# A change to a kernel

A Trainium2 kernel in Tile. Each change is traced through the code before it is run; then its result is given, and at the end why.

## The inputs

From the reference program:

~~~python
D_MODEL = 1024
BATCH = 1
SEQ = 512
DEPTH = 2
SSD_HEADS = 8
SSD_HEAD_DIM = 64
SSD_INNER = SSD_HEADS * SSD_HEAD_DIM
SSD_GROUPS = 2
SSD_STATE = 64
SSD_CONV = 5
SSD_CHUNK = 128
SSD_CONV_CH = SSD_INNER + 2 * SSD_GROUPS * SSD_STATE
S5_GROUP_CH = 16
S5_GROUPS = 24
S5_WIDTH = S5_GROUPS * S5_GROUP_CH
S5_STATE = 64
S5_MAX_RE = -1e-4
RET_HEADS = 8
RET_HEAD_DIM = 64
RET_WIDTH = RET_HEADS * RET_HEAD_DIM
RET_CHUNK = 128
ROPE_BASE = 10000.0
N_BRANCH = 3
D_FF = 2816
EPS = 1e-6
IN_PROJ_SIZES = (SSD_INNER, SSD_CONV_CH, 2 * SSD_HEADS, S5_WIDTH,
                 RET_WIDTH, RET_WIDTH, RET_WIDTH, RET_WIDTH, N_BRANCH * D_MODEL)
D_IN_PROJ = sum(IN_PROJ_SIZES)
kernel_name = 'hybrid_ssd_s5_retention_macaron_encoder'
~~~

The reference program's inputs, by name, type and shape:

~~~text
x: float32 [1, 512, 1024]
ffn1_norm: float32 [2, 1024]
ffn1_w_gate: float32 [2, 1024, 2816]
ffn1_w_up: float32 [2, 1024, 2816]
ffn1_w_down: float32 [2, 2816, 1024]
mix_norm: float32 [2, 1024]
w_in: float32 [2, 1024, 6800]
b_gate: float32 [2, 3072]
ssd_conv_w: float32 [2, 5, 768]
ssd_conv_b: float32 [2, 768]
ssd_dt_bias: float32 [2, 2, 8]
ssd_a_log: float32 [2, 2, 8]
ssd_d: float32 [2, 8]
ssd_norm: float32 [2, 512]
w_br_ssd: float32 [2, 512, 1024]
s5_lam_re: float32 [2, 2, 24, 64]
s5_lam_im: float32 [2, 2, 24, 64]
s5_log_step: float32 [2, 2, 24]
s5_b_re: float32 [2, 24, 64, 16]
s5_b_im: float32 [2, 24, 64, 16]
s5_c_re: float32 [2, 2, 24, 16, 64]
s5_c_im: float32 [2, 2, 24, 16, 64]
s5_d: float32 [2, 24, 16]
s5_glu_wv: float32 [2, 384, 384]
s5_glu_wg: float32 [2, 384, 384]
w_br_s5: float32 [2, 384, 1024]
ret_norm: float32 [2, 512]
w_br_ret: float32 [2, 512, 1024]
w_out: float32 [2, 1024, 1024]
ffn2_norm: float32 [2, 1024]
ffn2_w_gate: float32 [2, 1024, 2816]
ffn2_w_up: float32 [2, 1024, 2816]
ffn2_w_down: float32 [2, 2816, 1024]
final_norm: float32 [1024]
~~~

## The kernel

This version passes the check below. Parts that the changes do not touch are left out, as marked.

~~~python
import math
from contextlib import ExitStack
import numpy as np
import concourse.bass as bass
import concourse.tile as tile
from concourse import mybir
from concourse._compat import with_exitstack
F32 = mybir.dt.float32
F32R = mybir.dt.float32r
I32 = mybir.dt.int32
AF = mybir.ActivationFunctionType
ALU = mybir.AluOpType
AX = mybir.AxisListType
PSUM = bass.MemoryType.PSUM
P = 128
D = 1024
KD = D // P
S = 512
NT = S // P
FF = 2816
EPS = 1e-6
# ... lines 22 to 28 stand in the diff
NC = S // CH
C_ID, C_UI, C_LS, C_LI, C_US = 0, 128, 256, 384, 512
C_COS = 640
C_SIN = C_COS + 128
C_KD = C_SIN + 128
C_GAM = C_KD + 16
C_E16 = C_GAM + 8
C_N = C_E16 + 16
# ... lines 37 to 62 left out
M_MI, M_MO, M_MT, M_CF, M_RT, M_N = 0, 1024, 2048, 2560, 2816, 3328
V_N1, V_MX, V_N2, V_FN, V_BG, V_CB = 0, 16, 32, 48, 56, 104
W_CW, W_S5D = 0, 60
class Core:
    def __init__(self, ctx, tc, consts):
        self.tc, self.nc = tc, tc.nc
        nc = self.nc
        self.c1 = ctx.enter_context(tc.tile_pool(name="c1", bufs=1))
        self.wp = ctx.enter_context(tc.tile_pool(name="wp", bufs=3))
        self.tp = ctx.enter_context(tc.tile_pool(name="tp", bufs=2))
        self.ps = ctx.enter_context(tc.tile_pool(name="ps", bufs=4, space=PSUM))
        self.dr = ctx.enter_context(tc.tile_pool(name="dr", bufs=2, space=bass.MemoryType.DRAM))
# ... lines 75 to 87 left out
        self.hh = [None] * KD
        self.hl = [None] * KD
        self.x = [self.c1.tile([P, S], F32, name=f"x{k}") for k in range(KD)]
        self.nmh = self.c1.tile([P, 64], F32, name="nmh")
        nc.vector.memset(self.nmh, -0.5)
    def bank(self, tag="mm"):
        return self.ps.tile([P, 512], F32, tag=tag, name=f"ps_{tag}", bufs=3 if tag == "mm" else 5)
    def wload(self, src, nk, n):
        nc = self.nc
        st = self.wp.tile([P, 1024], F32, tag="wst", name="wst")
        sv = st[:, :nk * n]
        nc.sync.dma_start(sv.rearrange("p (k n) -> p k n", k=nk), src.rearrange("(k p) n -> p k n", p=P))
        hi = self.wp.tile([P, 1024], F32R, tag="whi", name="whi")
        lo = self.wp.tile([P, 1024], F32R, tag="wlo", name="wlo")
        nc.scalar.activation(hi[:, :nk * n], sv, AF.Copy)
        nc.vector.tensor_tensor(lo[:, :nk * n], sv, hi[:, :nk * n].bitcast(F32), ALU.subtract)
        return (hi[:, :nk * n].rearrange("p (k n) -> p k n", k=nk),
                lo[:, :nk * n].rearrange("p (k n) -> p k n", k=nk))
    def mm3(self, out, lh, ll, rh, rl, first, last):
        mm = self.nc.tensor.matmul
        mm(out, lh, rh, start=first, stop=False)
        mm(out, lh, rl, start=False, stop=False)
        mm(out, ll, rh, start=False, stop=last)
    def split(self, hi, lo, src, eng=None):
        self.nc.scalar.activation(hi, src, AF.Copy)
        (eng or self.nc.vector).tensor_tensor(lo, src, hi.bitcast(F32), ALU.subtract)
    def norm_k(self, k, gcol):
        nc = self.nc
        x = self.x[k]
        self.hh[k] = self.c1.tile([P, S], F32R, tag=f"hh{k}", name=f"hh{k}")
        self.hl[k] = self.c1.tile([P, S], F32R, tag=f"hl{k}", name=f"hl{k}")
# ... lines 119 to 128 left out
    def norm_fin(self):
# ... lines 130 to 133 left out
        pb = self.bank("sm")
# ... lines 135 to 147 left out
        self.rbc = self.c1.tile([P, S], F32, tag="rbc", name="rbc")
        nc.vector.tensor_copy(self.rbc, pr)
    def ffn(self, ap, wg, wu, wd, after, side=iter(())):
        nc = self.nc
        blocks = ((0, 10), (10, 22))
        for bi, (m0, m1) in enumerate(blocks):
# ... lines 154 to 177 left out
            nk = (m1 - m0) // 2
            for d in range(KD):
                pd = self.bank()
                for q in range(2):
                    r0 = (m0 + q * nk) * P
                    wh, wl = self.wload(wd[r0:r0 + nk * P, d * P:(d + 1) * P], nk, P)
# ... lines 184 to 191 left out
        with self.tc.high_priority(offset=-LAG):
            next(side, None)
    def load_x(self, x, ap):
# ... lines 195 to 200 left out
        for k in range(KD):
            pb = self.bank("sm")
# ... lines 203 to 205 left out
    def load_vecs(self, i):
# ... lines 207 to 224 left out
        for v, o, n in ((v1, self.vec, 116), (v2, self.vec2, 76)):
            pb = self.bank("sm")
# ... lines 227 to 230 left out
    def store_out(self, out, ap):
# ... lines 232 to 235 left out
        for t in range(NT):
            o = ap.tile([P, D], F32, tag="o", name="o", bufs=2)
            for h in range(2):
                pb = self.bank("sm")
# ... lines 240 to 243 left out
    def proj_td(self, w, c0, n):
# ... lines 245 to 247 left out
        nk = min(KD, 1024 // n)
        ws = [self.wload(w[kc * P:(kc + nk) * P, c0:c0 + n], nk, n) for kc in range(0, KD, nk)]
        for t in range(NT):
            tc_ = slice(t * P, (t + 1) * P)
            for k in range(KD):
                wh, wl = ws[k // nk]
# ... lines 254 to 256 left out
    def proj_dt(self, w, c0):
        pb = self.bank()
        wh, wl = self.wload(w[:, c0:c0 + P], KD, P)
        for k in range(KD):
            self.mm3(pb, wh[:, k], wl[:, k], self.hh[k], self.hl[k], k == 0, k == KD - 1)
        return pb
# ... lines 263 to 266 left out
    def bc(self, ap, shape):
        return ap.to_broadcast(shape)
    def retention(self, w, L, bh, bl, mid=lambda: None):
        nc = self.nc
        con = self.con
        with self.tc.tile_pool(name="ret", bufs=2) as rp:
            for hg in range(2):
# ... lines 274 to 286 left out
                for t in range(NT):
                    kr = self.rotary(rp, kv[t], t)
                    kd = rp.tile([P, 4, 2, 64], F32, tag="kd", name="kd", bufs=1)
                    dec = con[:, C_KD + 8 * hg:C_KD + 8 * hg + 8].rearrange("p (h d) -> p h d", d=2)
                    nc.vector.tensor_tensor(kd, self.bc(kr.rearrange("p (h e) -> p h e", h=4).unsqueeze(2), [P, 4, 2, 64]),
                                            self.bc(dec.unsqueeze(3), [P, 4, 2, 64]), ALU.mult)
                    pb = self.bank("sm")
# ... lines 294 to 302 left out
                st = rp.tile([P, NT, 256], F32, tag="st", name="st", bufs=1)
# ... lines 304 to 317 left out
                for t in range(NT):
                    tc_ = slice(t * P, (t + 1) * P)
# ... lines 320 to 328 left out
                    for h in range(4):
                        o = 64 * (h % 2)
                        nc.tensor.matmul(psc[h % 2][:, (h // 2) * P:(h // 2 + 1) * P], kT[o:o + 64, h // 2, tc_],
# ... lines 332 to 337 left out
                    py = self.bank("sm")
                    for h in range(4):
                        hs = slice(h * 64, (h + 1) * 64)
                        nc.tensor.matmul(py[:, hs], pm[:, h * P:(h + 1) * P], v[:, t, hs], start=True, stop=False)
                        nc.tensor.matmul(py[:, hs], qdT[:, h * P:(h + 1) * P], st[:, t, hs], start=False, stop=True)
                    y2 = rp.tile([P, 256], F32, tag="y2", name="y2")
                    nc.scalar.activation(y2, py[:, :256], AF.Square)
                    ss = rp.tile([P, 4], F32, tag="ss", name="ss")
                    nc.vector.tensor_reduce(ss, y2.rearrange("p (h e) -> p h e", h=4), AX.X, ALU.add)
                    nc.vector.tensor_scalar(ss, ss, 1.0 / 64, EPS, ALU.mult, ALU.add)
                    rs = rp.tile([P, 4], F32, tag="rs", name="rs")
                    nc.gpsimd.tensor_tensor(rs, ss, self.nmh[:, :4], ALU.pow)
                    y = rp.tile([P, 256], F32, tag="y", name="y")
                    nc.vector.tensor_tensor(y.rearrange("p (h e) -> p h e", h=4),
                                            py[:, :256].rearrange("p (h e) -> p h e", h=4),
                                            self.bc(rs.unsqueeze(2), [P, 4, 64]), ALU.mult)
                    nc.gpsimd.tensor_tensor(y, y, sg[:, t], ALU.mult)
                    self.to_branch(y, 2, bh[2 * hg:], bl[2 * hg:], t, 68 + 4 * L + 2 * hg)
    def rotary(self, rp, pv, t, twice=False):
        nc = self.nc
        raw = rp.tile([P, 4, 2, 32], F32, tag="raw", name="raw")
        nc.scalar.activation(raw.rearrange("p h a e -> p (h a e)"), pv, AF.Copy, scale=self.rtd[:, t:t + 1])
        m = rp.tile([P, 2, 4, 32], F32, tag="rotm", name="rotm")
        c = rp.tile([P, 2, 4, 32], F32, tag="rotc", name="rotc")
        cs = self.bc(self.con[:, C_COS + 32 * t:C_COS + 32 * t + 32].unsqueeze(1), [P, 4, 32])
        sn = self.bc(self.con[:, C_SIN + 32 * t:C_SIN + 32 * t + 32].unsqueeze(1), [P, 4, 32])
# ... lines 364 to 368 left out
        for a, op in ((0, ALU.subtract), (1, ALU.add)):
            nc.vector.tensor_tensor(o[:, :, :, a], self.bc(c[:, a].unsqueeze(2), [P, 4, w, 32]),
                                    self.bc(m[:, a].unsqueeze(2), [P, 4, w, 32]), op)
        return o.rearrange("p h w a e -> p (h w a e)")
    def to_branch(self, y, n, bh, bl, t, gcol):
        nc = self.nc
        pb = self.bank("sm")
        for j in range(n):
            nc.tensor.transpose(pb[:, j * P:(j + 1) * P], y[:, j * P:(j + 1) * P], self.id)
        for j in range(n):
            g = self.vec2[:, gcol + j:gcol + j + 1]
            src, hi = pb[:, j * P:(j + 1) * P], bh[j][:, t * P:(t + 1) * P]
            nc.scalar.activation(hi, src, AF.Copy, scale=g)
            nc.vector.scalar_tensor_tensor(bl[j][:, t * P:(t + 1) * P], src, g, hi.bitcast(F32), ALU.mult, ALU.subtract)
# ... lines 383 to 401 left out
    def softplus(self, pool, x, n, tag):
# ... lines 403 to 410 left out
        v.tensor_tensor(e, e, d, ALU.mult)
        v.tensor_tensor(d, e, e, ALU.mult)
        s = pool.tile([P, n], F32, tag=tag + "s", name="sp_s")
        v.tensor_scalar(s, d, 1.0 / 17.0, None, ALU.mult)
        for f in (15.0, 13.0, 11.0, 9.0, 7.0, 5.0, 3.0):
            v.scalar_tensor_tensor(s, s, 1.0 / f, d, ALU.add, ALU.mult)
        v.scalar_tensor_tensor(s, s, 1.0, e, ALU.add, ALU.mult)
# ... lines 418 to 424 stand in the diff
        ui, li = con[:, C_UI:C_UI + P], con[:, C_LI:C_LI + P]
        with self.tc.tile_pool(name="ssd", bufs=1) as sp:
            dtb = self.row_bc(sp, i["ssd_dt_bias"][L].rearrange("d h -> (d h)"), 16, "dtb")
            alb = self.row_bc(sp, i["ssd_a_log"][L].rearrange("d h -> (d h)"), 16, "alb")
            dsk = self.row_bc(sp, i["ssd_d"][L], 8, "dsk")
            wst = sp.tile([P, KD, 16], F32, name="dtw")
            nc.sync.dma_start(wst, w[:, DT0:DT0 + 16].rearrange("(k p) n -> p k n", p=P))
            wdt = sp.tile([P, KD, 32], F32R, name="dtw2")
            self.split(wdt[:, :, 0:16], wdt[:, :, 16:32], wst)
            pdt = self.bank("sm")
            for k in range(KD):
                nc.tensor.matmul(pdt[:32], wdt[:, k], self.hh[k], start=k == 0, stop=False)
                nc.tensor.matmul(pdt[:16], wdt[:, k, 0:16], self.hl[k], start=False, stop=k == KD - 1)
            dts = sp.tile([32, S], F32, tag="y", name="dts", bufs=3)
            nc.scalar.activation(dts, pdt[:32], AF.Copy)
            ptd = self.bank("sm")
# ... lines 441 to 451 left out
            nc.vector.scalar_tensor_tensor(da, dt.rearrange("p (t d) -> p t d", d=16), -1.0,
                                           self.bc(a.unsqueeze(1), [P, NT, 16]), ALU.mult, ALU.mult)
# ... lines 454 to 457 left out
            pd = self.bank("sm")
            daf = da.rearrange("p t d -> p (t d)")
            for j, m in enumerate((con[:, C_LS:C_LS + P], con[:, C_US:C_US + P], ui, li, self.ones)):
                nc.tensor.matmul(pd[:, 64 * j:64 * j + 64], m, daf, start=True, stop=True)
            dec = sp.tile([P, 5, NT, 2, 8], F32, name="dec")
            nc.scalar.activation(dec.rearrange("p j t d h -> p (j t d h)"), pd[:, :320], AF.Exp)
            dt4 = dt.rearrange("p (t d h) -> p t d h", d=2, h=8)
            wds = sp.tile([P, NT, 2, 8], F32, name="wds")
            tot = sp.tile([P, NT, 2, 4], F32, name="tot")
            for d in range(2):
# ... lines 468 to 480 stand in the diff
                acc = sp.tile([P, S], F32, tag="y", name="cacc", bufs=3)
                wc = [self.vec2[:, W_CW + 30 * L + 6 * j + c:W_CW + 30 * L + 6 * j + c + 1] for j in range(5)]
                nc.scalar.activation(acc, pad[:, 0:S], AF.Copy, scale=wc[0])
                for j in range(1, 5):
                    nc.vector.scalar_tensor_tensor(acc, pad[:, j:j + S], wc[j], acc, ALU.mult, ALU.add)
                o = bT if c == 4 else cT if c == 5 else acc
                nc.scalar.activation(o, acc, AF.Silu, bias=self.vec[:, V_CB + 6 * L + c:V_CB + 6 * L + c + 1])
                if c < 5:
                    pt = self.bank("sm")
                    for t in range(NT):
# ... lines 491 to 501 stand in the diff
                    for g in range(2):
                        nc.tensor.matmul(pst[64 * g:64 * g + 64, :256], btd[:, t, 64 * g:64 * g + 64],
# ... lines 504 to 514 stand in the diff
                for t in range(NT):
# ... lines 516 to 521 stand in the diff
                                     start=True, stop=True)
                gm = sp.tile([P, 2, 2, P], F32, tag="gm", name="gm")
                for g in range(2):
                    for d, m in ((0, ui), (1, li)):
# ... lines 526 to 580 stand in the diff
                yield from self.s5_params(i, L, keep, sp, sd)
            pet, pot, bb, ct, m8, cd = self.s5k
            with self.tc.tile_pool(name="s5q", bufs=1) as bp:
                for b in range(NB):
                    yield from self.s5_mats(L, b, bp, m8, pet, pot, bb, ct, cd, sd)
    def s5_params(self, i, L, keep, sp, sd):
        nc = self.nc
        v = nc.vector
        tt, ts_, stt = v.tensor_tensor, v.tensor_scalar, v.scalar_tensor_tensor
        n = GRP
# ... lines 591 to 593 left out
        for nm in ("s5_lam_re", "s5_lam_im"):
            raw = sp.tile([n, 2, 64], F32, tag="lraw", name="lraw", bufs=2)
            nc.scalar.dma_start(raw, i[nm][L].rearrange("d g p -> g d p"))
            pb = self.bank("sm")
            nc.tensor.transpose(pb[:, :n], raw.rearrange("g d p -> g (d p)"), self.id[:n, :n])
            o = new(nm)
            v.tensor_copy(o, pb[:, :n])
            lam.append(o)
# ... lines 602 to 635 left out
        hs = new("hs")
        nc.scalar.activation(u[:, 0], nr_, AF.Sin, bias=hp)
        nc.scalar.activation(u[:, 1], r, AF.Sin)
        nc.scalar.activation(hs, r, AF.Sin, scale=0.5)
        nr = new("nr")
        tt(nr, em, u[:, 0], ALU.mult)
        tt(hs, hs, hs, ALU.mult)
        stt(nr, hs, -2.0, nr, ALU.mult, ALU.add)
# ... lines 644 to 648 left out
        den, t1, t2 = new("den"), new("t1"), new("t2")
# ... lines 650 to 656 left out
        tt(t2, lbi, li, ALU.mult)
        tt(t1, t1, t2, ALU.add)
        tt(cf[:, 0], t1, den, ALU.mult)
        tt(t1, lbi, lr, ALU.mult)
        tt(t2, nr, li, ALU.mult)
        tt(t1, t1, t2, ALU.subtract)
# ... lines 663 to 673 left out
        def pair(t, *ix):
            return t[(slice(None), 0) + ix], t[(slice(None), 1) + ix]
        for a0, a1, b in ((1, 2, 1), (1, 3, 2), (1, 5, 4)):
            bb = pair(pw, slice(b, b + 1))
            m = a1 - a0
            cmul(pair(pw, slice(a0 + b, a1 + b)), pair(pw, slice(a0, a1)),
                 tuple(self.bc(q, [P, m, n]) for q in bb), [m, n], v, f"cm{m}")
# ... lines 681 to 685 left out
        gp = nc.gpsimd
        with self.tc.tile_pool(name="s5r", bufs=1) as rp:
            rt = rp.tile([P, 2, n, NC], F32, tag="rt", name="rt")
# ... lines 689 to 693 left out
            gp.memset(rt[:, 0, :, 0:1], 1.0)
            gp.memset(rt[:, 1, :, 0:1], 0.0)
            half = 1
            while half < NC:
                step_ = n if half < 32 else n // 2
                for q0 in range(0, n, step_):
                    q = slice(q0, q0 + step_)
                    bb = tuple(self.bc(e[:, q].unsqueeze(2), [P, step_, half]) for e in pair(base))
                    cmul(pair(rt, q, slice(half, 2 * half)), pair(rt, q, slice(0, half)), bb,
                         [step_, half], gp, "cmr", rp)
                    if half >= 4:
                        yield
                if 2 * half < NC:
                    nb = sp.tile([P, 2, n], F32, tag="ubr", name="ubr", bufs=2)
                    cmul(pair(nb), pair(base), pair(base), [n], gp, "cmur")
                    base = nb
                half *= 2
            for q0 in range(0, n, n // 4):
                q = slice(q0, q0 + n // 4)
                n2 = rp.tile([P, n // 4, NC], F32, tag="cmr", name="n2")
                n3 = rp.tile([P, n // 4, NC], F32, tag="cmrz", name="n3")
                gp.tensor_tensor(n2, rt[:, 0, q], rt[:, 0, q], ALU.mult)
                gp.tensor_tensor(n3, rt[:, 1, q], rt[:, 1, q], ALU.mult)
                gp.tensor_tensor(n2, n2, n3, ALU.add)
                v.tensor_scalar(n2, n2, -0.5, 1.5, ALU.mult, ALU.add)
                gp.tensor_tensor(rt[:, 0, q], rt[:, 0, q], n2, ALU.mult)
                gp.tensor_tensor(rt[:, 1, q], rt[:, 1, q], n2, ALU.mult)
                yield
            for b in range(NB):
                nc.sync.dma_start(sd[b, :, M_RT:M_RT + 512].rearrange("p (r g c) -> p r g c", r=2, g=GB),
# ... lines 724 to 734 left out
        with self.tc.tile_pool(name="s5c", bufs=1) as qp:
            bb = keep.tile([P, 2, n, 16], F32, tag="bb", name="bb")
            braw = qp.tile([P, 2, n, 16], F32, tag="braw", name="braw")
            for ri, nm in enumerate(("s5_b_re", "s5_b_im")):
                for d in range(2):
                    nc.scalar.dma_start(braw[64 * d:64 * d + 64, ri], i[nm][L].rearrange("g p i -> p g i"))
            cmul(pair(bb), pair(braw), tuple(self.bc(q.unsqueeze(2), [P, n, 16]) for q in pair(cf)), [n, 16], v, "cmb", qp)
            ct = keep.tile([P, 2, n * 16], F32, tag="ct", name="ct")
            for ri, nm in enumerate(("s5_c_re", "s5_c_im")):
                craw = qp.tile([P, 3, 2, 64], F32, tag="craw", name="craw")
                for d in range(2):
                    nc.scalar.dma_start(craw[:, :, d], i[nm][L, d].rearrange("(b g) o p -> (g o) b p", b=3))
                pb = self.bank("sm")
                for b in range(3):
                    nc.tensor.transpose(pb[:, b * P:(b + 1) * P], craw[:, b].rearrange("x d p -> x (d p)"), self.id)
                nc.scalar.activation(ct[:, ri], pb[:, :384], AF.Copy, scale=1.0 if ri == 0 else -1.0)
        cd = keep.tile([P, 2, GB * 80], F32, name="cd")
# ... lines 752 to 777 stand in the diff
                for g in range(GB):
                    p0 = 64 * (b % 2) + 16 * g
                    nc.sync.dma_start(yt[p0:p0 + 16, b // 2],
                                      yd[b, :, g * NC:(g + 1) * NC].rearrange("(t o) c -> o t c", o=16))
            yh = sp.tile([P, 3, S], F32R, name="yh")
            yl = sp.tile([P, 3, S], F32R, name="yl")
            for k in range(3):
                self.split(yh[:, k], yl[:, k], yt[:, k].rearrange("p s c -> p (s c)"))
            for m in range(3):
                pp = []
                for nm in ("s5_glu_wg", "s5_glu_wv"):
                    wh, wl = self.wload(i[nm][L][:, m * P:(m + 1) * P], 3, P)
                    pb = self.bank()
                    for k in range(3):
                        self.mm3(pb, wh[:, k], wl[:, k], yh[:, k], yl[:, k], k == 0, k == 2)
                    pp.append(pb)
                sg = sp.tile([P, S], F32, tag="sg", name="sg")
                nc.scalar.activation(sg, pp[0], AF.Tanh, scale=0.5)
                o = sp.tile([P, S], F32, tag="go", name="go")
                v.scalar_tensor_tensor(o.rearrange("p (c s) -> p s c", s=CH), sg.rearrange("p (s c) -> p s c", s=CH),
                                       1.0, pp[1].rearrange("p (s c) -> p s c", s=CH), ALU.add, ALU.mult)
                nc.scalar.activation(bh[m], o, AF.Copy, scale=0.5)
                v.scalar_tensor_tensor(bl[m], o, 0.5, bh[m].bitcast(F32), ALU.mult, ALU.subtract)
    def s5_mats(self, L, b, sp, m8, pet, pot, bb, ct, cd, sd):
        nc = self.nc
        v, gp = nc.vector, nc.gpsimd
        gs = slice(GB * b, GB * b + GB)
        def outer(dst, a, c, shape, sub, tag):
            t = sp.tile([P] + shape, F32, tag=tag, name="ot")
            gp.tensor_tensor(t, a[1], c[1], ALU.mult)
# ... lines 808 to 811 left out
        pr, pi = (self.bc(pet[:, ri, gs].unsqueeze(3), [P] + sh) for ri in range(2))
        br, bi = (self.bc(bb[:, ri, gs].unsqueeze(2), [P] + sh) for ri in range(2))
        outer(xe[:, 0], (pr, pi), (br, bi), sh, True, "ot")
        outer(xe[:, 1], (pr, pi), (bi, br), sh, False, "ot")
        cv = ct.rearrange("p r (g o) -> p r g o", o=16)
        for ri in range(2):
            gp.tensor_copy(cd[:, ri].rearrange("p (g x) -> p g x", x=80)[:, :, 0:16], cv[:, ri, gs])
        mat = sp.tile([P, M_RT], F32, tag="mat", name="mat")
        mi = mat[:, M_MI:M_MI + 1024].rearrange("p (r g d x) -> p r g d x", r=2, g=GB, d=2)
        mo = mat[:, M_MO:M_MO + 1024].rearrange("p (r g t o) -> p r g t o", r=2, g=GB, t=CH)
        mt = mat[:, M_MT:M_MT + 512].rearrange("p (g t o) -> p g t o", g=GB, t=CH)
        cf = mat[:, M_CF:M_CF + 256].rearrange("p (g c) -> p g c", g=GB)
        yield
        pm = [self.bank("sm"), self.bank("sm")]
        for ri in range(2):
            for g in range(GB):
                for d in range(2):
                    c0 = (ri * GB + g) * 64
                    ds_ = slice(64 * d, 64 * d + 64)
# ... lines 831 to 835 left out
        pk = self.bank("sm")
# ... lines 837 to 843 left out
        v.scalar_tensor_tensor(kt[:, 7], self.con[:64, C_E16:C_E16 + 16], self.s5d[:, NB * L + b:NB * L + b + 1],
                               kt[:, 7], ALU.mult, ALU.add)
        pw = self.bank("sm")
        for t in range(CH):
# ... lines 848 to 850 left out
        nc.scalar.activation(mt.rearrange("p g t o -> p t g o"), pw.rearrange("p (t g o) -> p t g o", t=CH, g=GB), AF.Copy)
        sh2 = [GB, CH, 16]
        pr, pi = (self.bc(pot[:, ri, gs].unsqueeze(3), [P] + sh2) for ri in range(2))
        cr, cn = (self.bc(cv[:, ri, gs].unsqueeze(2), [P] + sh2) for ri in range(2))
        outer(mo[:, 0], (pr, pi), (cr, cn), sh2, False, "ot")
        outer(mo[:, 1], (pr, pi), (cn, cr), sh2, True, "ot")
        gp.tensor_copy(cf, self.bc(m8[:, gs].unsqueeze(2), [P, GB, NC]))
        gp.memset(cf[:, :, 0:1], 0.0)
        nc.sync.dma_start(sd[b, :, :M_RT], mat)
    def s5_block(self, b, sp, uc, sd, yd):
# ... lines 861 to 867 stand in the diff
        mt = mat[:, M_MT:M_MT + 512].rearrange("p (g t) -> p g t", g=GB)
        cf = mat[:, M_CF:M_CF + 256]
        rt = mat[:, M_RT:M_RT + 512].rearrange("p (r g c) -> p r g c", r=2, g=GB)
        pS = self.bank("sm")
        for ri in range(2):
            for g in range(GB):
                c0 = (ri * GB + g) * NC
# ... lines 875 to 882 stand in the diff
            for ri in range(2):
                src = s4[ds_, ri] if d == 0 else s4[ds_, ri, :, ::-1]
                v.tensor_tensor(za[ds_, ri], src, rt[ds_, 0], ALU.mult)
                v.tensor_tensor(zb[ds_, ri], src, rt[ds_, 1], ALU.mult)
        gp.tensor_tensor(z[:, 0], za[:, 0], zb[:, 1], ALU.add)
        gp.tensor_tensor(z[:, 1], za[:, 1], zb[:, 0], ALU.subtract)
        it = sp.tile([P, 2, GB, NC], F32, tag="it", name="it")
# ... lines 890 to 897 stand in the diff
        h = sp.tile([P, 2, GB, NC], F32, tag="z", name="h", bufs=2)
        gp.memset(h[0:64, :, :, 0:1], 0.0)
        gp.memset(h[64:128, :, :, NC - 1:NC], 0.0)
        for ri, op in ((0, ALU.subtract), (1, ALU.add)):
            v.tensor_tensor(h[0:64, ri, :, 1:NC], za[0:64, ri, :, 0:NC - 1], zb[0:64, 1 - ri, :, 0:NC - 1], op)
            v.tensor_tensor(h[64:128, ri, :, 0:NC - 1], za[64:128, ri, :, NC - 2::-1], zb[64:128, 1 - ri, :, NC - 2::-1], op)
        py = self.bank("sm")
        for g in range(GB):
            o = py[:, g * NC:(g + 1) * NC]
            nc.tensor.matmul(o, mt[:, g], uc[:, GB * b + g], start=True, stop=False)
# ... lines 908 to 910 left out
        nc.scalar.activation(yg, py[:, :n], AF.Gelu_apprx_tanh)
        nc.sync.dma_start(yd[b], yg)
    def gates(self, i, L, mp):
        nc = self.nc
        for b in range(3):
            for m in range(KD):
                pg = self.proj_dt(i["w_in"][L], GATE0 + b * D + m * P)
                gt = mp.tile([P, S], F32, tag="gate", name="gate", bufs=NGATE)
                nc.vector.tensor_tensor(gt, pg, self.rbc, ALU.mult)
# ... lines 920 to 928 stand in the diff
            for k in range(nk):
                self.mm3(py, wh[:, k], wl[:, k], bh[k], bl[k], k == 0, k == nk - 1)
            if b == 0:
                nc.vector.scalar_tensor_tensor(mixed[m], gt, 1.0, py, ALU.add, ALU.mult)
            else:
                nc.vector.scalar_tensor_tensor(gt, gt, 1.0, py, ALU.add, ALU.mult)
                nc.gpsimd.tensor_tensor(mixed[m], mixed[m], gt, ALU.add)
            if last is not None:
# ... lines 937 to 974 stand in the diff
    c.load_vecs(i)
    with tc.tile_pool(name="xin", bufs=1) as ap:
        c.load_x(i["x"], ap)
    for k in range(KD):
        c.norm_k(k, V_N1)
    c.norm_fin()
    for L in range(2):
        sd = c.dr.tile([NB, P, M_N], F32, tag="sd", name="sd")
        with tc.tile_pool(name="ffa", bufs=1) as ap:
            side = c.s5_prep(i, L, sd)
# ... lines 985 to 989 left out
        c.mixer(i, L, lambda d: c.norm_k(d, V_N2 + 8 * L), sd)
        c.norm_fin()
        with tc.tile_pool(name="ffb", bufs=1) as ap:
# ... lines 993 to 995 left out
    with tc.tile_pool(name="op", bufs=1) as ap:
        c.store_out(out, ap)
_INS = ['x', 'ffn1_norm', 'ffn1_w_gate', 'ffn1_w_up', 'ffn1_w_down', 'mix_norm', 'w_in', 'b_gate',
        'ssd_conv_w', 'ssd_conv_b', 'ssd_dt_bias', 'ssd_a_log', 'ssd_d', 'ssd_norm', 'w_br_ssd',
        's5_lam_re', 's5_lam_im', 's5_log_step', 's5_b_re', 's5_b_im', 's5_c_re', 's5_c_im', 's5_d',
        's5_glu_wv', 's5_glu_wg', 'w_br_s5', 'ret_norm', 'w_br_ret', 'w_out',
        'ffn2_norm', 'ffn2_w_gate', 'ffn2_w_up', 'ffn2_w_down', 'final_norm']
def kernel(**inputs):
    import concourse.bacc as bacc
    from concourse.bass_utils import run_bass_kernel_spmd
    nc = bacc.Bacc("TRN2", target_bir_lowering=False, num_devices=1)
    arrays, aps = {}, {}
    for name in _INS:
        a = np.ascontiguousarray(inputs[name])
        arrays[f"in_{name}"] = a
        aps[name] = nc.dram_tensor(f"in_{name}", a.shape, mybir.dt.from_np(a.dtype), kind="ExternalInput").ap()
# ... lines 1012 to 1018 stand in the diff
~~~

## The check

Each version is built for the chip and then run in the instruction-level simulator with its race detector on. The run must end, and the outputs must be finite and agree with the reference within bounds. A version can fail by a data race, a semaphore race, a deadlock, NaN or inf, wrong values, a read of memory that it has not written, or a refusal by the build. The simulator fills memory that was never written with NaN and refuses most reads of bytes that still belong to an earlier tile. Tile gives a tile its slot at its first write; tiles of one tag take their slots in the order in which the code first writes them, while other ready work may be reordered; a deadlock over slots is found when the kernel is built. The race detector takes semaphore waits and drains, with what follows from them, as order. Queue order serves between TensorE's matmuls and transposes, except in the row-tile case below; on another engine it does not order a compute instruction's write after an earlier compute instruction's read, whatever the distance. It also counts as data races, when nothing orders them, two engines on one PSUM bank and 32-partition quadrant, reads included; two matmuls from different row tiles of one tiling mode into one bank and quadrant; and two Pool instructions in which different Q7 cores both read or both write the same 16 partitions, the cores being counted from each operand's start partition. A wait on an engine's compute instruction covers its earlier compute instructions. Most reads of SBUF or PSUM bytes last written under another tensor's name are refused, padding included.

## Change 1, to the kernel above

~~~diff
--- before.py
+++ after.py
@@ -22,7 +22,7 @@
 Z0, XBC0, DT0, U0, Q0, K0, V0, G0, GATE0 = 0, 512, 1280, 1296, 1680, 2192, 2704, 3216, 3728
 GRP = 24
 GB = 4
-NGATE = 10
+NGATE = 5
 LAG = 400
 NB = GRP // GB
 CH = 8
@@ -418,7 +418,7 @@
         v.tensor_scalar(d, x, 0.0, None, ALU.max)
         v.scalar_tensor_tensor(s, s, 2.0, d, ALU.mult, ALU.add)
         return s
-    def ssd(self, i, L, bh, bl):
+    def ssd(self, i, L, xs, hook=lambda: None):
         nc = self.nc
         con = self.con
         w = i["w_in"][L]
@@ -468,13 +468,12 @@
                 nc.vector.tensor_tensor(wds[:, :, d], dt4[:, :, d], dec[:, d, :, d], ALU.mult)
                 for g in range(2):
                     nc.vector.tensor_copy(tot[64 * g:64 * g + 64, :, d], dec[64 * g:64 * g + 64, 4, :, d, 4 * g:4 * g + 4])
-            xs = sp.tile([P, NT, 512], F32, name="xs")
             bT = sp.tile([P, S], F32, name="bT")
             cT = sp.tile([P, S], F32, name="cT")
             btd = sp.tile([P, NT, P], F32, name="btd")
             for c in (4, 0, 1, 2, 3, 5):
                 pb = self.proj_dt(w, XBC0 + c * P)
-                pad = sp.tile([P, S + 4], F32, tag="pad", name="pad")
+                pad = sp.tile([P, S + 4], F32, tag="rb", name="pad", bufs=2)
                 nc.gpsimd.memset(pad[:, 0:2], 0.0)
                 nc.gpsimd.memset(pad[:, S + 2:S + 4], 0.0)
                 nc.vector.tensor_tensor(pad[:, 2:S + 2], pb, self.rbc, ALU.mult)
@@ -491,11 +490,14 @@
                         nc.tensor.transpose(pt[:, t * P:(t + 1) * P], o[:, t * P:(t + 1) * P], self.id)
                     dst = btd if c == 4 else xs[:, :, c * P:(c + 1) * P]
                     nc.vector.tensor_copy(dst, pt.rearrange("p (t c) -> p t c", t=NT))
-            st = sp.tile([P, NT, 2, 4, 64], F32, name="sst")
+            hook()
+            st = sp.tile([P, 6, 256], F32, name="sst")
+            def stv(t, d):
+                return st[:, 2 * t + d - 1].rearrange("p (h e) -> p h e", h=4)
             for d, order in ((0, (0, 1, 2, 3)), (1, (3, 2, 1, 0))):
                 for ci in range(3):
                     t, tn = order[ci], order[ci + 1]
-                    xw = sp.tile([P, 8, 64], F32, tag="xw", name="xw", bufs=2)
+                    xw = sp.tile([P, 8, 64], F32, tag="bm", name="xw", bufs=2)
                     nc.gpsimd.tensor_tensor(xw, xs[:, t].rearrange("p (h e) -> p h e", h=8),
                                             self.bc(wds[:, t, d].unsqueeze(2), [P, 8, 64]), ALU.mult)
                     pst = self.bank("sm")
@@ -504,11 +506,12 @@
                                          xw[:, 4 * g:4 * g + 4].rearrange("p h e -> p (h e)"), start=True, stop=True)
                     pv = pst[:, :256].rearrange("p (h e) -> p h e", h=4)
                     if ci == 0:
-                        nc.vector.tensor_copy(st[:, tn, d], pv)
+                        nc.vector.tensor_copy(stv(tn, d), pv)
                     else:
-                        nc.vector.tensor_tensor(st[:, tn, d], st[:, t, d],
+                        nc.vector.tensor_tensor(stv(tn, d), stv(t, d),
                                                 self.bc(tot[:, t, d].unsqueeze(2), [P, 4, 64]), ALU.mult)
-                        nc.vector.tensor_tensor(st[:, tn, d], st[:, tn, d], pv, ALU.add)
+                        nc.vector.tensor_tensor(stv(tn, d), stv(tn, d), pv, ALU.add)
+            hook()
             sz = sp.tile([P, NT, 512], F32, name="sz")
             for j in range(2):
                 zv = self.proj_td(w, Z0 + 256 * j, 256)
@@ -516,6 +519,26 @@
                     nc.scalar.activation(sz[:, t, 256 * j:256 * j + 256], zv[t], AF.Silu, scale=self.rtd[:, t:t + 1])
             for t in range(NT):
                 tc_ = slice(t * P, (t + 1) * P)
+                hook()
+                w_ = sp.tile([P, 512], F32, tag="y", name="w_", bufs=3)
+                w3 = w_.rearrange("p (h e) -> p h e", h=8)
+                nc.gpsimd.tensor_tensor(w3, xs[:, t].rearrange("p (h e) -> p h e", h=8),
+                                        self.bc(dsk.unsqueeze(2), [P, 8, 64]), ALU.mult)
+                d0, d1 = (1 if t == 0 else 0), (1 if t == NT - 1 else 2)
+                po = [self.bank("sm"), self.bank("sm")]
+                for g in range(2):
+                    gs = slice(64 * g, 64 * g + 64)
+                    nc.tensor.matmul(po[g][:, d0 * 256:d1 * 256], cT[gs, tc_],
+                                     st[gs, 2 * t + d0 - 1:2 * t + d1 - 1].rearrange("p d x -> p (d x)"),
+                                     start=True, stop=True)
+                t2 = sp.tile([P, 2, 8, 64], F32, tag="t2", name="t2")
+                for d in range(d0, d1):
+                    for g in range(2):
+                        nc.vector.tensor_tensor(t2[:, d, 4 * g:4 * g + 4],
+                                                po[g][:, d * 256:(d + 1) * 256].rearrange("p (h e) -> p h e", h=4),
+                                                self.bc(dec[:, 2 + d, t, d, 4 * g:4 * g + 4].unsqueeze(2), [P, 4, 64]),
+                                                ALU.mult)
+                    nc.gpsimd.tensor_tensor(w3, w3, t2[:, d], ALU.add)
                 pgs = [self.bank("sm"), self.bank("sm")]
                 for g in range(2):
                     nc.tensor.matmul(pgs[g][:, :P], bT[64 * g:64 * g + 64, tc_], cT[64 * g:64 * g + 64, tc_],
@@ -526,55 +549,38 @@
                         nc.vector.tensor_tensor(gm[:, d, g], pgs[g][:, :P], m, ALU.mult)
                 py = self.bank("sm")
                 for g in range(2):
-                    tds = []
+                    hs = slice(4 * g, 4 * g + 4)
+                    bm = sp.tile([P, 4, P], F32, tag="bm", name="bm", bufs=2)
+                    nc.gpsimd.tensor_tensor(bm, self.bc(gm[:, 0, g].unsqueeze(1), [P, 4, P]),
+                                            self.bc(dt4[:, t, 0, hs].unsqueeze(2), [P, 4, P]), ALU.mult)
+                    for h in range(4):
+                        nc.vector.scalar_tensor_tensor(bm[:, h], gm[:, 1, g], dt4[:, t, 1, 4 * g + h:4 * g + h + 1],
+                                                       bm[:, h], ALU.mult, ALU.add)
+                    seg = self.bank("sm")
                     for d, m, lm in ((0, ui, self.ls_r), (1, li, self.us_r)):
-                        seg = self.bank("sm")
                         rb = sp.tile([P, 2, 4, P], F32R, tag="rb", name="rb", bufs=2)
                         for j, s_ in enumerate((dah.bitcast(F32), dal)):
                             (nc.vector if j == 0 else nc.gpsimd).tensor_tensor(
                                 rb[:, j], self.bc(m.unsqueeze(1), [P, 4, P]),
                                 self.bc(s_[:, t, 8 * d + 4 * g:8 * d + 4 * g + 4].unsqueeze(2), [P, 4, P]), ALU.mult)
                         for j in range(2):
-                            nc.tensor.matmul(seg, lm, rb[:, j].rearrange("p h t -> p (h t)"), start=j == 0, stop=j == 1)
-                        e = sp.tile([P, 4, P], F32, tag="e", name="e", bufs=3)
-                        nc.scalar.activation(e.rearrange("p h t -> p (h t)"), seg, AF.Exp)
-                        for h in range(4):
-                            nc.vector.scalar_tensor_tensor(e[:, h], e[:, h], dt4[:, t, d, 4 * g + h:4 * g + h + 1],
-                                                           gm[:, d, g], ALU.mult, ALU.mult)
-                        tds.append(e)
-                    nc.vector.tensor_tensor(tds[0], tds[0], tds[1], ALU.add)
+                            nc.tensor.matmul(seg, lm, rb[:, j].rearrange("p h t -> p (h t)"),
+                                             start=d + j == 0, stop=d + j == 2)
+                    e = sp.tile([P, 4, P], F32, tag="e", name="e", bufs=3)
+                    nc.scalar.activation(e.rearrange("p h t -> p (h t)"), seg, AF.Exp)
+                    nc.vector.tensor_tensor(e, e, bm, ALU.mult)
                     for h in range(4):
-                        hs = slice((4 * g + h) * 64, (4 * g + h + 1) * 64)
-                        nc.tensor.matmul(py[:, hs], tds[0][:, h], xs[:, t, hs], start=True, stop=True)
-                y = sp.tile([P, 512], F32, tag="y", name="y", bufs=3)
-                y3 = y.rearrange("p (h e) -> p h e", h=8)
-                nc.gpsimd.tensor_tensor(y3, xs[:, t].rearrange("p (h e) -> p h e", h=8),
-                                        self.bc(dsk.unsqueeze(2), [P, 8, 64]), ALU.mult)
-                nc.vector.tensor_tensor(y, y, py, ALU.add)
-                d0, d1 = (1 if t == 0 else 0), (1 if t == NT - 1 else 2)
-                po = [self.bank("sm"), self.bank("sm")]
-                for g in range(2):
-                    nc.tensor.matmul(po[g][:, d0 * 256:d1 * 256], cT[64 * g:64 * g + 64, tc_],
-                                     st[64 * g:64 * g + 64, t, d0:d1].rearrange("p d h e -> p (d h e)"),
-                                     start=True, stop=True)
-                t2 = sp.tile([P, 2, 8, 64], F32, tag="t2", name="t2")
-                for d in range(d0, d1):
-                    for g in range(2):
-                        nc.vector.tensor_tensor(t2[:, d, 4 * g:4 * g + 4],
-                                                po[g][:, d * 256:(d + 1) * 256].rearrange("p (h e) -> p h e", h=4),
-                                                self.bc(dec[:, 2 + d, t, d, 4 * g:4 * g + 4].unsqueeze(2), [P, 4, 64]),
-                                                ALU.mult)
-                    nc.gpsimd.tensor_tensor(y3, y3, t2[:, d], ALU.add)
-                nc.gpsimd.tensor_tensor(y, y, sz[:, t], ALU.mult)
+                        hc = slice((4 * g + h) * 64, (4 * g + h + 1) * 64)
+                        nc.tensor.matmul(py[:, hc], e[:, h], xs[:, t, hc], start=True, stop=True)
+                nc.vector.tensor_tensor(w_, w_, py, ALU.add)
+                nc.vector.tensor_tensor(w_, w_, sz[:, t], ALU.mult)
                 y2 = sp.tile([P, 512], F32, tag="y", name="y2", bufs=3)
-                nc.scalar.activation(y2, y, AF.Square)
                 ss = sp.tile([P, 1], F32, tag="ss", name="ss", bufs=2)
-                nc.vector.tensor_reduce(ss, y2, AX.X, ALU.add)
+                nc.scalar.activation(y2, w_, AF.Square, accum_out=ss)
                 nc.vector.tensor_scalar(ss, ss, 1.0 / 512, EPS, ALU.mult, ALU.add)
                 rs = sp.tile([P, 1], F32, tag="rs", name="rs", bufs=2)
                 nc.gpsimd.tensor_tensor(rs, ss, self.nmh[:, :1], ALU.pow)
-                nc.vector.tensor_scalar(y, y, rs, None, ALU.mult)
-                self.to_branch(y, 4, bh, bl, t, 60 + 4 * L)
+                nc.vector.tensor_scalar(xs[:, t], w_, rs, None, ALU.mult)
     def s5_prep(self, i, L, sd):
         with self.tc.tile_pool(name="s5k", bufs=1) as keep:
             with self.tc.tile_pool(name="s5p", bufs=1) as sp:
@@ -752,26 +758,24 @@
         gp.memset(cd, 0.0)
         self.s5k = (pet, pot, bb, ct, m8, cd)
         yield
-    def s5(self, i, L, bh, bl, sd, mid=lambda: None):
-        nc = self.nc
-        v, gp = nc.vector, nc.gpsimd
+    def s5_in(self, i, L, sp):
+        nc = self.nc
         w = i["w_in"][L]
         ud = self.dr.tile([3 * P, CH * NC], F32, tag="ud", name="ud")
-        yd = self.dr.tile([NB, P, GB * NC], F32, tag="yd", name="yd")
-        with self.tc.tile_pool(name="s5", bufs=1) as sp:
-            uc = sp.tile([P, GRP, NC], F32, name="uc")
-            for k in range(3):
-                pb = self.proj_dt(w, U0 + k * P)
-                uu = sp.tile([P, CH, NC], F32, tag="uu", name="uu")
-                v.tensor_tensor(uu, pb.rearrange("p (c s) -> p s c", s=CH),
-                                self.rbc.rearrange("p (c s) -> p s c", s=CH), ALU.mult)
-                nc.sync.dma_start(ud[k * P:(k + 1) * P], uu.rearrange("p s c -> p (s c)"))
-            for s_ in range(CH):
-                nc.sync.dma_start(uc[16 * s_:16 * s_ + 16],
-                                  ud[:, s_ * NC:(s_ + 1) * NC].rearrange("(g i) c -> i g c", i=16))
-            for b in range(NB):
-                self.s5_block(b, sp, uc, sd, yd)
-        mid()
+        for k in range(3):
+            pb = self.proj_dt(w, U0 + k * P)
+            uu = sp.tile([P, CH, NC], F32, tag="za", name="uu")
+            nc.vector.tensor_tensor(uu, pb.rearrange("p (c s) -> p s c", s=CH),
+                                    self.rbc.rearrange("p (c s) -> p s c", s=CH), ALU.mult)
+            nc.sync.dma_start(ud[k * P:(k + 1) * P], uu.rearrange("p s c -> p (s c)"))
+        uc = sp.tile([P, GRP, NC], F32, name="uc")
+        for s_ in range(CH):
+            nc.sync.dma_start(uc[16 * s_:16 * s_ + 16],
+                              ud[:, s_ * NC:(s_ + 1) * NC].rearrange("(g i) c -> i g c", i=16))
+        return uc
+    def s5_glu(self, i, L, bh, bl, yd):
+        nc = self.nc
+        v = nc.vector
         with self.tc.tile_pool(name="glu", bufs=1) as sp:
             yt = sp.tile([P, 3, CH, NC], F32, name="yt")
             for b in range(NB):
@@ -861,7 +865,7 @@
         nc = self.nc
         v, gp = nc.vector, nc.gpsimd
         n = GB * NC
-        mat = sp.tile([P, M_N], F32, tag="mat", name="mat", bufs=2)
+        mat = sp.tile([P, M_N], F32, tag="mat", name="mat")
         nc.sync.dma_start(mat, sd[b])
         mi = mat[:, M_MI:M_MI + 1024].rearrange("p (r g d) -> p r g d", r=2, g=GB)
         mo = mat[:, M_MO:M_MO + 1024].rearrange("p (r g t) -> p r g t", r=2, g=GB)
@@ -875,8 +879,8 @@
                 nc.tensor.matmul(pS[:, c0:c0 + NC], mi[:, ri, g], uc[:, GB * b + g],
                                  start=True, stop=True)
         s4 = pS.rearrange("p (r g c) -> p r g c", r=2, g=GB)
-        za = sp.tile([P, 2, GB, NC], F32, tag="za", name="za", bufs=2)
-        zb = sp.tile([P, 2, GB, NC], F32, tag="zb", name="zb", bufs=2)
+        za = sp.tile([P, 2, GB, NC], F32, tag="za", name="za")
+        zb = sp.tile([P, 2, GB, NC], F32, tag="zb", name="zb")
         z = sp.tile([P, 2, GB, NC], F32, tag="z", name="z", bufs=2)
         for d in range(2):
             ds_ = slice(64 * d, 64 * d + 64)
@@ -890,8 +894,8 @@
         for ri in range(2):
             v.tensor_tensor_scan(it[:, ri].rearrange("p g c -> p (g c)"), cf,
                                  z[:, ri].rearrange("p g c -> p (g c)"), 0.0, ALU.mult, ALU.add)
-        za = sp.tile([P, 2, GB, NC], F32, tag="za", name="ia", bufs=2)
-        zb = sp.tile([P, 2, GB, NC], F32, tag="zb", name="ib", bufs=2)
+        za = sp.tile([P, 2, GB, NC], F32, tag="za", name="ia")
+        zb = sp.tile([P, 2, GB, NC], F32, tag="zb", name="ib")
         for ri in range(2):
             gp.tensor_tensor(za[:, ri], it[:, ri], rt[:, 0], ALU.mult)
             gp.tensor_tensor(zb[:, ri], it[:, ri], rt[:, 1], ALU.mult)
@@ -920,9 +924,10 @@
                 c = 24 * L + 8 * b + m
                 nc.scalar.activation(gt, gt, AF.Tanh, bias=self.hbg[:, c:c + 1], scale=0.5)
                 yield gt
-    def combine(self, b, nk, wbr, gts, bh, bl, mixed, last=None):
+    def combine(self, b, nk, wbr, gts, bh, bl, mixed, fill, last=None):
         nc = self.nc
         for m in range(KD):
+            fill(b * KD + m + 1)
             gt = gts[b * KD + m]
             wh, wl = self.wload(wbr[:, m * P:(m + 1) * P], nk, P)
             py = self.bank()
@@ -937,38 +942,54 @@
                 last(m)
     def mixer(self, i, L, after, sd):
         nc = self.nc
-        with self.tc.tile_pool(name="mxb", bufs=1) as mp:
-            def br(n):
-                return ([mp.tile([P, S], F32R, tag=f"bh{k}", name="bh") for k in range(n)],
-                        [mp.tile([P, S], F32R, tag=f"bl{k}", name="bl") for k in range(n)])
+        pool = self.tc.tile_pool
+        with pool(name="mxb", bufs=1) as mp:
             gen = self.gates(i, L, mp)
             gts = []
             def fill(n):
                 while len(gts) < min(n, 3 * KD):
                     gts.append(next(gen))
-            bh, bl = br(4)
-            self.ssd(i, L, bh, bl)
-            fill(NGATE)
-            with self.tc.tile_pool(name="mix", bufs=1) as xp:
-                mixed = [xp.tile([P, S], F32, name=f"mixed{m}") for m in range(KD)]
-                self.combine(0, 4, i["w_br_ssd"][L], gts, bh, bl, mixed)
-                bh, bl = br(3)
-                self.s5(i, L, bh, bl, sd, lambda: fill(NGATE + KD))
-                self.combine(1, 3, i["w_br_s5"][L], gts, bh, bl, mixed)
-                bh, bl = br(4)
-                self.retention(i["w_in"][L], L, bh, bl, lambda: fill(3 * KD))
-                with self.tc.tile_pool(name="mxo", bufs=1) as op:
-                    mh = [op.tile([P, S], F32R, name=f"mh{m}") for m in range(KD)]
-                    ml = [op.tile([P, S], F32R, name=f"ml{m}") for m in range(KD)]
-                    self.combine(2, 4, i["w_br_ret"][L], gts, bh, bl, mixed,
-                                 lambda m: self.split(mh[m], ml[m], mixed[m]))
-                    for d in range(KD):
-                        pb = self.bank()
-                        wh, wl = self.wload(i["w_out"][L][:, d * P:(d + 1) * P], KD, P)
-                        for k in range(KD):
-                            self.mm3(pb, wh[:, k], wl[:, k], mh[k], ml[k], k == 0, k == KD - 1)
-                        nc.vector.scalar_tensor_tensor(self.x[d], pb, 0.5, self.x[d], ALU.mult, ALU.add)
-                        after(d)
+            def br(p, n, nm):
+                return ([p.tile([P, S], F32R, tag=f"{nm}h{k}", name="bh") for k in range(n)],
+                        [p.tile([P, S], F32R, tag=f"{nm}l{k}", name="bl") for k in range(n)])
+            with pool(name="xsp", bufs=1) as xsp:
+                xs = xsp.tile([P, NT, 512], F32, name="xs")
+                yd = self.dr.tile([NB, P, GB * NC], F32, tag="yd", name="yd")
+                with pool(name="s5", bufs=1) as s5p:
+                    uc = self.s5_in(i, L, s5p)
+                    blocks = iter(range(NB))
+                    def hook():
+                        b = next(blocks, None)
+                        if b is not None:
+                            self.s5_block(b, s5p, uc, sd, yd)
+                    self.ssd(i, L, xs, hook)
+                    fill(NGATE)
+                with pool(name="mix", bufs=1) as xp:
+                    mixed = [xp.tile([P, S], F32, name=f"mixed{m}") for m in range(KD)]
+                    with pool(name="bra", bufs=1) as bp:
+                        bh, bl = br(bp, 4, "a")
+                        for t in range(NT):
+                            self.to_branch(xs[:, t], 4, bh, bl, t, 60 + 4 * L)
+                        self.combine(0, 4, i["w_br_ssd"][L], gts, bh, bl, mixed, fill)
+                        bh, bl = br(bp, 3, "a")
+                        self.s5_glu(i, L, bh, bl, yd)
+                        self.combine(1, 3, i["w_br_s5"][L], gts, bh, bl, mixed, fill)
+                    with pool(name="brc", bufs=1) as bp:
+                        bh, bl = br(bp, 4, "c")
+                        self.retention(i["w_in"][L], L, bh, bl)
+                        fill(3 * KD)
+                        with pool(name="mxo", bufs=1) as op:
+                            mh = [op.tile([P, S], F32R, name=f"mh{m}") for m in range(KD)]
+                            ml = [op.tile([P, S], F32R, name=f"ml{m}") for m in range(KD)]
+                            self.combine(2, 4, i["w_br_ret"][L], gts, bh, bl, mixed, fill,
+                                         lambda m: self.split(mh[m], ml[m], mixed[m]))
+                            for d in range(KD):
+                                pb = self.bank()
+                                wh, wl = self.wload(i["w_out"][L][:, d * P:(d + 1) * P], KD, P)
+                                for k in range(KD):
+                                    self.mm3(pb, wh[:, k], wl[:, k], mh[k], ml[k], k == 0, k == KD - 1)
+                                nc.vector.scalar_tensor_tensor(self.x[d], pb, 0.5, self.x[d], ALU.mult, ALU.add)
+                                after(d)
 @with_exitstack
 def hybrid_encoder_kernel(ctx: ExitStack, tc: tile.TileContext, i, out):
     c = Core(ctx, tc, i["consts"])
@@ -1012,7 +1033,7 @@
     arrays["in_consts"] = const_table()
     aps["consts"] = nc.dram_tensor("in_consts", (P, C_ALL), F32, kind="ExternalInput").ap()
     out = nc.dram_tensor("out", (1, S, D), F32, kind="ExternalOutput").ap()
-    with tile.TileContext(nc) as tc:
+    with tile.TileContext(nc, schedule_with_timeline_sim=True) as tc:
         hybrid_encoder_kernel(tc, aps, out)
     r = run_bass_kernel_spmd(nc, [arrays], core_ids=[0])
     return r.results[0]["out"]
~~~

### Trace

1. The hunks in order.
- `NGATE` 10 to 5: slots of tag `gate` in pool `mxb`, `[P, 512]` F32 each.
- `ssd` signature: takes `xs` and `hook` and no longer takes `bh, bl`.
- Conv part: `xs` leaves pool `ssd`; `pad` moves to tag `rb`, bufs 2.
- States: `st` becomes `[P, 6, 256]`, indexed by `stv`; `xw` moves to tag `bm`; two `hook()` calls.
- Chunk loop: the `po`/`t2` part moves to the front; `w_` is added on tag `y`.
- Intra-chunk part: one `seg` bank per `g` takes both directions; `bm` is added; `accum_out=ss` is used; the result goes to `xs[:, t]`.
- `s5` is split into `s5_in` (`uu` on tag `za`, plus `uc`) and `s5_glu`.
- `s5_block`: `mat`, `za`, `zb` drop to one slot.
- `combine`: calls `fill(b * KD + m + 1)` before each gate is used.
- `mixer`: new pool nesting; `fill(3 * KD)` moves to after `retention`.
- `TileContext(..., schedule_with_timeline_sim=True)`.

2. `stv` and the state reads. The index is `2 * t + d - 1`. Forward writes tn = 1, 2, 3 with d = 0, giving 1, 3, 5. Backward writes tn = 2, 1, 0 with d = 1, giving 4, 2, 0. All six rows are written. The matmul reads `2*t+d0-1 : 2*t+d1-1`: t=0 gives 0:1, t=1 gives 1:3, t=2 gives 3:5, t=3 gives 5:6. The widths 1, 2, 2, 1 times 256 match `d0 * 256:d1 * 256`. No unwritten row is read, and `t2` is read only for the d that was written. Closed.

3. Does adding both directions in one `seg` before the Exp change the values? The flags: (d,j) = (0,0) has `start`, (0,1) and (1,0) have neither, (1,1) has sum 2 and `stop`. One accumulation group covers one whole bank. Entry [s, t'] of the forward term sums k > s with k <= t', nonempty only for t' > s. The backward term sums k < s with k >= t', nonempty only for t' < s. At the diagonal both are empty and exp gives 1. `bm` is `gm0*dt0 + gm1*dt1`, where `gm` carries the ui and li masks. Above the diagonal only gm0 lives, below only gm1, and on it both, each with factor 1. This equals the old sum, given that `C_LS`, `C_UI` and the others hold the triangles their names say. The table itself is left out. Closed.

4. New operands. `scalar_tensor_tensor(bm[:, h], gm[:, 1, g], dt4[...], bm[:, h])` runs on VectorE with all SBUF inputs starting at partition 0. The Pool ops on `bm`, `w3` and `xw` touch SBUF only. `w_ + py` has one PSUM input. `y2, w_, accum_out=ss` is on ScalarE, whose ACTIVATE has an accumulator output; the next reader of `ss` is on VectorE and gets a wait from Tile. `xs[:, t]` is overwritten after the py matmuls and the `w3` product have read it, and the overwrite reads `w_`, which depends on both. Closed.

5. Tag sharing. `pad` needs 516*4 = 2064 bytes and `rb` 4096. `xw` and `bm` are both 2048. `dts` and the `cacc` tiles are finished before `w_` and `y2` rotate through three `y` slots. Each is read through the name that wrote it. Closed.

6. `sm` banks, five slots, in first-write order per t: po0, po1, pgs0, pgs1, seg(g=0), py, seg(g=1). po is released by `t2`, pgs by `gm`, and seg by the Exp. `py` is first written after seg(g=0), and only `py` spans the second seg. No holder but `py` waits for a later bank; `py` waits for that of seg(g=1), for which the other four slots are released without it. `s5_block` inside `hook()` takes `pS` and `py` and releases both itself. Closed.

7. `s5_block` with single slots. `za`/`zb` feed `z`, and then `ia`/`ib` take the slots once the `z` ops have read them; `h` reads `ia`/`ib` before the next block. Lines 908 to 910 are left out but stand after `h`. `uu` on tag `za` is released by its DMA to `ud`. Blocks: one hook after the conv, one after the states, four in the t loop, making 6 = NB, so every `yd[b]` is written before `s5_glu`. Closed.

8. Space. In the ssd phase `mxb` falls from 36 KiB to 10 KiB, `xsp` adds 8 KiB and `s5` roughly 30 KiB, while pool `ssd` loses `xs`, the `pad` slot, the old `xw` slots and part of `st` and gains `bm`. The net change is small, and the total cannot be formed because the contents of `c1` are partly left out.

9. Gate slots. `gates` does, per gate: `pg = self.proj_dt(...)` (a bank of tag `mm`, 3 slots), then `nc.vector.tensor_tensor(gt, pg, self.rbc, ALU.mult)` as the first write of `gt`, then Tanh and `yield`. A gate is released after its last reader in `combine`.
- After ssd: `fill(5)` makes gates 0 to 4 in five slots.
- combine(0): m=0 to 4 fill nothing. m=5 calls `fill(6)`: gate 5 takes the slot of gate 0, whose reader at m=0 is earlier in the code. m=7 leaves `len(gts)` = 8.
- combine(1): m=0 `fill(9)`, m=7 `fill(16)`. Gate 15 comes just before its use. At the end 16 gates are made and all are consumed.
- After retention: `fill(3 * KD)` = `fill(24)` makes gates 16 to 23, eight tiles, before combine(2) has been written out. Five slots hold gates 16 to 20.

10. Can the scheduler escape by pulling combine(2) forward? Gate 21's first write needs a slot, hence the release of one of gates 16 to 20. The earliest such release is gate 16's, by the combine(2) m=0 instruction `scalar_tensor_tensor(gt, gt, 1.0, py, ...)` and the Pool add after it. That instruction needs `py = self.bank()`, tag `mm`. First writes of tag `mm` keep code order: pg21, pg22, pg23, then this `py`. pg16 to pg20 are released by their gate writes. pg21 takes one bank and is read only by gate 21's blocked write. pg22 and pg23 take the other two, and their readers write gates 22 and 23, which are also behind gate 21. All three `mm` banks are then held. `py` must wait for pg21's bank.

11. The cycle in full: gate 21 write -> slot of gate 16 -> combine(2) m=0 -> `py` bank -> pg21 released -> gate 21 write. Even the other gates (17 to 20) are released only by m=1 to 4, further behind. Could the weights break it? `wp` has three slots per tag, and those of gates 21 to 23 are released once their matmuls run, so they neither add to nor remove the cycle. The old code had 10 slots against at most 8 unread gates here, so it stood clear.

12. Does `schedule_with_timeline_sim=True` change this? A different ordering policy cannot supply a sixth gate slot or a fourth `mm` bank, and the order of first writes within a tag stays.

13. Weighing. Steps 2 to 7 close. The fault of steps 9 to 11 holds on every schedule and lies in layer L=0 already. The build should find it as a deadlock over slots, before any value is simulated. A space refusal is the only rival, and step 8 shows little growth. The forecast is a deadlock at build, from `fill(3 * KD)` with five gate slots.

Verdict before the run: it deadlocks (chance of passing: 3 in 100).

### Result

The version deadlocked.

~~~text
DeadlockException: Deadlock detected!
Tile gate_7815 (needed by I-7816, InstTensorTensor from kernel.py::923) is waiting for a slot of tag 'gate' (without tag= or offset=, a tile's tag is its name) of pool 'mxb' (bufs=5); all of that tag's slots are held by gate_7645, gate_7679, gate_7713, gate_7747, gate_7781.
Tile ps_mm_7911 (needed by I-7912, InstMatmult from kernel.py::108) is waiting for a slot of tag 'mm' of pool 'ps' (bufs=3); all of that tag's slots are held by ps_mm_7784, ps_mm_7818, ps_mm_7852.
Tile whi_7976 (needed by I-7978, InstActivation from kernel.py::102) is waiting for a slot of tag 'whi' (without tag= or offset=, a tile's tag is its name) of pool 'wp' (bufs=3); all of that tag's slots are held by whi_7907, whi_7930, whi_7953.
Tile wst_8043 (needed by I-8044, InstDMACopy from kernel.py::99) is waiting for a slot of tag 'wst' (without tag= or offset=, a tile's tag is its name) of pool 'wp' (bufs=3); all of that tag's slots are held by wst_7974, wst_7997, wst_8020.
If the tiles on a line above must be live at the same time, raise bufs= for their tag or give some of them another tag.
  line 1036, in kernel: with tile.TileContext(nc, schedule_with_timeline_sim=True) as tc:
~~~

## Trying a fix

Steps 9 to 11 found this fault. gate_7815 is their gate 21; gate_7645 to gate_7781 are gates 16 to 20; ps_mm_7911 is the `py` of combine(2), m=0; ps_mm_7784, ps_mm_7818 and ps_mm_7852 are pg21 to pg23. The prefetch must stop at five unread gates.

~~~diff
--- before.py
+++ after.py
@@ -978,5 +978,5 @@
                         bh, bl = br(bp, 4, "c")
                         self.retention(i["w_in"][L], L, bh, bl)
-                        fill(3 * KD)
+                        fill(2 * KD + NGATE)
                         with pool(name="mxo", bufs=1) as op:
                             mh = [op.tile([P, S], F32R, name=f"mh{m}") for m in range(KD)]
~~~

After retention, `fill(21)` makes gates 16 to 20 in slots whose gates were all read in earlier combines. Then m=5, 6 and 7 fill gates 21, 22 and 23 after the readers of 16, 17 and 18. No gate write waits for a later bank. No tile or byte is added. What remains is a fault that the deadlock hid: a race among the interleaved s5 blocks, or a value. Steps 2 to 7 close most of these. Chance of passing: 85 in 100.

The patched version passed the check.

The run confirms that five gates filled ahead break the cycle; it was simulated, not run on a chip. It cures the fault and gives up the early making of the last three gates. "The prefetch must stop at five unread gates" is too strict: by the code, gates six and seven would hold two of the three `mm` banks and leave one for `py`; gate eight closes the cycle. No other printed `fill` call needs mending.

## Why change 1 failed

The deciding rule comes from the message and the stated Tile behaviour: a slot is freed only after its holder's last use, and first writes within a tag keep code order. A blocked consumer of a bank therefore keeps that bank from any later tile of the tag. Before the change the same `fill(3 * KD)` was protected by ten slots against eight unread gates.

On a chip. The build stops while the instructions are being ordered, so no program exists and nothing reaches a chip.

The trace in hindsight. The forecast was right, and steps 9 to 11 decided it. Step 11's remark that the weights "neither add to nor remove the cycle" fits the message: its `whi` and `wst` lines are likely `combine` weights queued behind `py`.

Step 3 rested on the left-out constant table, and step 7 took the left-out lines 908 to 910 of `s5_block` as harmless. Step 8 could form no total. The patched version keeps all of that code and passes, which settles those doubts for the check. The layer named in step 13, L=0, is not printed in the message, but the code gives both layers the same counts.

To carry over. When a change lowers the slot count of a tag, recount every bulk producer call that runs before its consumers: keeping the unread tiles within the slots is safe for that tag. Where they exceed the slots, check whether the consumer needs a slot of another tag, all of whose slots the blocked producers would hold.
